# Modulated block: gated recurrence and windowed attention, then convolutional gated feed-forward

A Trainium2 kernel in raw Bass, and a series of changes to it. Each change is traced through the code, then its result is given.

The kernel runs in blocks: `setup_block` normalises and modulates the input, `mixer_block` loops over 8 head pairs, `merge_block` mixes the results, and `ffn_block` applies a convolutional gated feed-forward in three groups. Weights arrive by DMA from the sync engine, and the scalar engine writes the high part and the vector engine the low part of each block in `raw` for the matmuls on the tensor engine. In the mixer seven weight blocks a turn share the three slots of `raw`; `raw_in` counts 16 for each load into a slot, and `w_lo` counts the finished splits that free one. Each engine runs its own program, and within a block explicit semaphores order the hand-overs. `dve_step` orders the vector engine's own dependent steps, with a fixed count `STEPS` for each turn.

## The inputs

The reference program's inputs, by name, type and shape:

~~~text
x: float32 [1, 1024, 1024]
c: float32 [1, 1024]
ctx: float32 [1, 256, 1024]
c_ctx: float32 [1024]
w_mod: float32 [1, 1024, 6144]
b_mod: float32 [1, 6144]
norm_mix_g: float32 [1, 1024]
norm_ffn_g: float32 [1, 1024]
w_in: float32 [1, 1024, 7168]
lru_conv_w: float32 [1, 4, 1024]
lru_conv_b: float32 [1, 1024]
lru_wa: float32 [1, 2, 8, 128, 128]
lru_ba: float32 [1, 2, 1024]
lru_wx: float32 [1, 2, 8, 128, 128]
lru_bx: float32 [1, 2, 1024]
lru_lambda: float32 [1, 2, 1024]
q_norm_g: float32 [1, 64]
k_norm_g: float32 [1, 64]
na_rpb: float32 [1, 16, 15, 31]
w_rnn_out: float32 [1, 1024, 1024]
w_na_out: float32 [1, 1024, 1024]
w_out: float32 [1, 1024, 1024]
w_up: float32 [1, 1024, 5632]
ffn_conv_w: float32 [1, 3, 5632]
ffn_conv_b: float32 [1, 5632]
w_down: float32 [1, 2816, 1024]
~~~

## The kernel

This version passes the check below. Parts that the changes do not touch are left out, as marked.

~~~python
from contextlib import ExitStack
import numpy as np
import concourse.bass as bass
from concourse import mybir
F32 = mybir.dt.float32
F32R = mybir.dt.float32r
ALU = mybir.AluOpType
ACT = mybir.ActivationFunctionType
AX_X = mybir.AxisListType.X
P = 128
D = 1024
KC = D // P
T = 1024
C = 256
N = C + T
GW = 64
HD = 64
PAIRS = KC
NT = T // P
NCT = C // P
WIN = 8
FF = 2816
FC = FF // P
GROUPS = (8, 7, 7)
UP_UNITS = 2 * FC
FF_UNITS = UP_UNITS + KC * len(GROUPS)
EPS = 1e-6
NEG = -1e30
HALF = 512
assert sum(GROUPS) == FC
KEY_ROW0 = [min(max(2 * t - WIN // 2, 0), 2 * NT - WIN) for t in range(NT)]
KEY_ROWS = [9 if 2 <= t <= 5 else 8 for t in range(NT)]
BIAS_ROW0 = [KEY_ROW0[t] - 2 * t + WIN - 1 for t in range(NT)]
BIAS_ROWS = 14
def three_passes(pe, out, w_hi, w_lo, x_hi, x_lo, chunks):
    last = None
    for k in range(chunks):
# ... lines 38 to 41 left out
def build(nc, xT, ctxT, svec, w_mod, b_mod, gains, w_fm, w_qkv, lru_w, lru_p, qk_g, rpb,
          w_mix, w_ff, ffn_p, consts, neg_row, outT, yr_d, yn_d, smr_d, smn_d, bias_d):
    with ExitStack() as top:
        def sem(name):
            return top.enter_context(nc.semaphore(name))
        def sbuf(stack, name, shape, dt=F32):
            return stack.enter_context(nc.sbuf_tensor(name, shape, dt))
        def psum(stack, name, shape):
            return stack.enter_context(nc.psum_tensor(name, shape, F32))
# ... lines 51 to 68 left out
def setup_block(nc, sem, sbuf, psum, xT, ctxT, svec, w_mod, b_mod, gains, lru_p,
                mod, gain, ones, eps, lrup, decay, xnh, xnl, rpb, bias_d):
    SL = 8
    with ExitStack() as st:
# ... lines 73 to 84 left out
        x_in = [sem(f"a_x_in{k}") for k in range(KC)]
        wm_in = [sem(f"a_wm_in{s}") for s in range(SL)]
        memset_done = sem("a_memset")
        silu_done = sem("a_silu")
        squared = sem("a_squared")
        sq_used = sem("a_sq_used")
        mod_ready = sem("a_mod_ready")
        mod_out = sem("a_mod_out")
        root = sem("a_root")
        scaled = sem("a_scaled")
        hi_done = sem("a_hi")
        dve_step = sem("a_dve_step")
        bias_set = [sem(f"a_bias_set{n}") for n in range(2)]
        lam_abs = sem("a_lam_abs")
        lam_exp = sem("a_lam_exp")
        groups = 6 * KC // SL
        with nc.Block() as block:
            @block.sync
            def _(sp):
# ... lines 104 to 117 left out
                with sp.Fori(1, groups) as g:
                    sp.wait_ge(mod_ready, g)
                    for s in range(SL):
                        sp.dma_start(wm[:, s, :, :], w_mod[bass.ds(g * SL + s, 1)]).then_inc(wm_in[s], 16)
                for lower in range(2):
                    sp.wait_ge(bias_set[lower], 16)
            @block.gpsimd
            def _(pool):
                pool.memset(ones[:, :], 1.0).then_inc(memset_done, 1)
                pool.memset(eps[:, :], EPS).then_inc(memset_done, 1)
            @block.tensor
            def _(pe):
# ... lines 130 to 146 left out
            def _(act):
# ... lines 148 to 157 left out
                act.activation(tmp[:, :], ss[:, :, :].rearrange("p a b -> p (a b)")[:, 0:N], ACT.Sqrt,
                               bias=eps[:, :], scale=1.0 / D).then_inc(root, 1)
                for k in range(KC):
                    act.wait_ge(scaled, k + 1)
# ... lines 162 to 165 left out
            def _(dve):
                steps = [0]
                def then(ins):
                    steps[0] += 1
                    ins.then_inc(dve_step, 1)
                    dve.wait_ge(dve_step, steps[0])
# ... lines 172 to 187 left out
                def mod_group(g):
                    dve.wait_ge(mod_ready, g + 1)
                    return dve.tensor_tensor(mod[:, bass.ds(g * SL, SL), :], mp[:, :, :],
                                             bm[:, bass.ds(g * SL, SL)].unsqueeze(2).broadcast_to([P, SL, 2]),
                                             ALU.add).then_inc(mod_out, 1)
                mod_group(0)
                mod_group(1)
                dve.wait_ge(mod_out, 2)
                for w in range(2):
                    then(dve.scalar_tensor_tensor(gm[:, w, :], mod[:, KC:2 * KC, w], 1.0, gain[:, 0, :],
                                                  ALU.add, ALU.mult))
                dve.wait_ge(root, 1)
                then(dve.reciprocal(rs[:, :], tmp[:, :]))
                then(dve.tensor_scalar(tmp[:, :], ss[:, :, :].rearrange("p a b -> p (a b)")[:, 0:N],
                                       -0.5 / D, -0.5 * EPS, ALU.mult, ALU.add))
                then(dve.tensor_tensor(tmp[:, :], tmp[:, :], rs[:, :], ALU.mult))
                then(dve.tensor_tensor(tmp[:, :], tmp[:, :], rs[:, :], ALU.mult))
                then(dve.scalar_tensor_tensor(rs[:, :], tmp[:, :], 1.5, rs[:, :], ALU.add, ALU.mult))
                for k in range(KC + 1):
                    if k < KC:
                        dve.scalar_tensor_tensor(xs[:, k, 0:C], xs[:, k, 0:C], gm[:, 1, k:k + 1], rs[:, 0:C],
                                                 ALU.mult, ALU.mult)
                        dve.scalar_tensor_tensor(xs[:, k, C:N], xs[:, k, C:N], gm[:, 0, k:k + 1], rs[:, C:N],
                                                 ALU.mult, ALU.mult).then_inc(scaled, 1)
                    if k >= 1:
                        j = k - 1
                        dve.wait_ge(scaled, k)
# ... lines 215 to 222 left out
RAW_SLOT = [0, 1, 2, 0, 1, 2, 1]
RAW_USE = [(0, 2), (0, 3), (0, 2), (1, 2), (1, 3), (1, 2), (2, 3)]
UNITS = 7
F_USES = 21
Q_TILES = NT + NCT
ATT = 2 * NT
def mixer_block(nc, sem, sbuf, psum, w_fm, w_qkv, lru_w, qk_g, bias_d, consts, neg_row,
                eps, lrup, decay, xnh, xnl, yr_d, yn_d, smr_d, smn_d):
    with ExitStack() as st:
# ... lines 232 to 244 left out
        gel = sbuf(st, "gel", [P, T])
        stage = sbuf(st, "stage", [P, HALF])
        kcT = sbuf(st, "kcT", [P, C])
        bias = sbuf(st, "bias", [P, 2, BIAS_ROWS, GW])
        cst = sbuf(st, "cst", [P, P + GW + 2 * NT * HD])
        negr = sbuf(st, "negr", [1, 2 * P + GW])
        gqk = sbuf(st, "gqk", [P, 2, HD])
        sqs = sbuf(st, "sqs", [P, 2, 256])
        ssq = sbuf(st, "ssq", [P, Q_TILES, 4])
        rstd = sbuf(st, "rstd", [P, 2, Q_TILES, 4])
        lw = sbuf(st, "lw", [P, 4, P])
        lp = sbuf(st, "lp", [P, 15])
        stat = sbuf(st, "stat", [P, ATT, 5])
        ysc = sbuf(st, "ysc", [P, ATT, 2])
        qrot, krot, swp = gR[:, 0:T], gI[:, 0:T], gA[:, 0:T]
        qrotT, krotT, qplT = pad[:, 261:261 + T], xc[:, 0:T], h0[:, 0:T]
        prob = [gA[:, 0:832], gR[:, 0:832]]
        probT1 = sbuf(st, "probT1", [P, 7 * P])
        probT = [x[:, 0:7 * P].rearrange("p (a b) -> p a b", b=P) for x in (gI, probT1)]
        ytok = gD[:, HALF:2 * HALF].rearrange("p (a b) -> p a b", b=P)
        yT = gD[:, 0:HALF]
        ident = cst[:, 0:P]
        colmask = cst[:, P:P + GW]
        cosT = cst[:, P + GW:P + GW + NT * HD].rearrange("p (t f) -> p t f", f=HD)
        sinT = cst[:, P + GW + NT * HD:].rearrange("p (t f) -> p t f", f=HD)
# ... lines 270 to 321 left out
        def raw_wait(eng, u, i):
            use, uses = RAW_USE[u]
            eng.wait_ge(raw_in[RAW_SLOT[u]], (i * uses + use + 1) * 16)
        SEGS = ((0, C), (C, C + HALF), (C + HALF, N))
        with nc.Block() as block:
            @block.sync
            def _(sp):
                sp.dma_start(cst[:, :], consts).then_inc(const_in, 16)
                sp.dma_start(negr[:, :], neg_row).then_inc(const_in, 16)
                sp.dma_start(gqk[:, :, :], bass.AP(tensor=qk_g.tensor, offset=0, ap=[[0, P], [HD, 2], [1, HD]]))\
                  .then_inc(const_in, 16)
                def load(u, i):
                    if u in (Q0, Q1, Q2):
                        src = w_qkv[bass.ds(i, 1), :, 1024 * (u - Q0):1024 * (u - Q0) + 1024]
                    else:
                        src = w_fm[bass.ds(i * 4 + (u - 3 if u else 0), 1), :, :]
                    sp.dma_start(raw[:, RAW_SLOT[u], :], src.rearrange("a p c -> (a p) c"))\
                      .then_inc(raw_in[RAW_SLOT[u]], 16)
                for u in (XR, Q0, Q1):
                    load(u, 0)
                sp.wait_ge(w_lo, XR + 1)
                load(Q2, 0)
                def store(dst, i, half, src, done):
                    rows = dst[bass.ds(i, 1), :, :] if half is None else \
                        dst[bass.ds(i, 1), :, HALF * half:HALF * half + HALF]
                    sp.dma_start(rows.rearrange("a p t -> (a p) t"), src).then_inc(done, 16)
                def turn(i, last):
                    sp.wait_ge(bound_done, i * ATT)
                    sp.dma_start(bias[:, :, :, :].rearrange("p h e c -> p h (e c)"),
                                 bias_d[:, bass.ds(i * 2, 2), 1:1 + BIAS_ROWS, :].rearrange("p h e c -> p h (e c)"))\
                      .then_inc(bias_in, 16)
                    sp.wait_ge(f_full, i * F_USES)
                    sp.dma_start(lw[:, :, :].rearrange("p a b -> p (a b)"),
                                 lru_w[bass.ds(i, 1)].rearrange("a p c -> (a p) c")).then_inc(lw_in, 16)
                    def next_block(u, before, n):
                        sp.wait_ge(w_lo, i * UNITS + before + 1)
                        load(u, n)
                    next_block(G, Q0, i)
                    next_block(MR, Q1, i)
                    next_block(MN, G, i)
                    if not last:
                        next_block(XR, Q2, i + 1)
                    sp.wait_ge(yr_ready, i + 1)
                    store(yr_d, i, None, gel[:, :], yr_out)
                    for j, dst in enumerate((smr_d, smr_d, smn_d, smn_d)):
                        sp.wait_ge(f_free, i * F_USES + (17 + j + 1))
                        store(dst, i, j % 2, stage[:, :], stage_out)
                        if not last and j in (1, 3):
                            next_block(*((Q0, MN), (Q1, MR))[j // 2], i + 1)
                    if not last:
                        sp.wait_ge(w_lo, i * UNITS + (UNITS + XR + 1))
                        load(Q2, i + 1)
                    for j in range(2):
                        sp.wait_ge(yt_ready, i * 2 + (j + 1))
                        store(yn_d, i, j, yT, yt_out)
                with sp.Fori(0, PAIRS - 1) as i:
                    turn(i, False)
                turn(PAIRS - 1, True)
                sp.wait_ge(yr_out, PAIRS * 16)
                sp.wait_ge(stage_out, PAIRS * 64)
                sp.wait_ge(yt_out, PAIRS * 32)
            @block.gpsimd
            def _(pool):
                pool.memset(pad[:, :], 0.0).then_inc(set_done, 1)
                pool.memset(ssq[:, :, :], 1.0).then_inc(set_done, 1)
                pool.wait_ge(const_in, 48)
                with pool.Fori(0, PAIRS) as i:
# ... lines 389 to 394 left out
            def _(pe):
                def f_bank(i, j):
                    pe.wait_ge(f_free, i * F_USES + max(j - 1, 0))
                    return f_ps[j % 2]
                def fm(i, j, u, slot, c0, c1):
                    bank = f_bank(i, j)
                    return three_passes(pe, bank[:, 0:c1 - c0], lambda k: fh[:, slot, k, :],
                                        lambda k: fl[:, slot, k, :], lambda k: xnh[:, k, c0:c1],
                                        lambda k: xnl[:, k, c0:c1], KC).then_inc(f_full, 1)
                def fm_block(i, j, u, segs):
                    pe.wait_ge(w_lo, i * UNITS + u + 1)
                    for n, (c0, c1) in enumerate(segs):
                        fm(i, j + n, u, 0 if u in (XR, MR) else 1, c0, c1)
                def q_tile(i, t):
                    c0 = C + P * t if t < NT else P * (t - NT)
                    w0 = 0 if t < NT else P
                    pe.wait_ge(q_free, i * Q_TILES + max(t - 1, 0))
                    last = three_passes(pe, q_ps[t % 2][:, w0:384], lambda k: xnh[:, k, c0:c0 + P],
                                        lambda k: xnl[:, k, c0:c0 + P], lambda k: qh[:, k, w0:384],
# ... lines 414 to 426 left out
                def transposes(i):
                    jobs = [("qp", 0), ("qp", 4), ("qr", 0), ("qr", 4), ("kr", 0), ("kr", 4), ("kc", 0)]
                    for n, (what, t0) in enumerate(jobs):
                        if n == 0:
                            pe.wait_ge(rope_q, i + 1)
                            pe.wait_ge(yr_ready, i + 1)
                            pe.wait_ge(pt_dve, i * ATT)
                            pe.wait_ge(yt_ready, i * 2)
                        if what == "kr" and t0 == 0:
# ... lines 436 to 494 left out
                def y_transposes(i, j):
                    pe.wait_ge(y_done, i * ATT + 8 * j + 8)
                    for b in range(4):
                        last = pe.transpose(t_ps[0][:, P * b:P * b + P], ytok[:, b, :], ident)
                    last.then_inc(yt_full, 1)
# ... lines 500 to 532 left out
            def _(act):
                def split_hi(u, i):
                    raw_wait(act, u, i)
                    if u in (Q0, Q1, Q2):
                        act.wait_ge(q_full, i * Q_TILES)
                    act.copy(hi_parts(u)[0], raw[:, RAW_SLOT[u], :]).then_inc(w_hi, 1)
                def f_evac(i, j, out, func, **kw):
                    act.wait_ge(f_full, i * F_USES + j + 1)
                    return act.activation(out, f_ps[j % 2][:, 0:out.shape[1]], func, **kw).then_inc(f_free, 1)
                def q_evac(i, t):
                    w0 = 0 if t < NT else P
                    act.wait_ge(q_full, i * Q_TILES + t + 1)
                    act.copy(qkv[:, t, w0:384], q_ps[t % 2][:, w0:384])
                    act.wait_ge(sq_used, i * Q_TILES + max(t - 1, 0))
                    act.activation(sqs[:, t % 2, w0:256], q_ps[t % 2][:, w0:256], ACT.Square).then_inc(q_free, 1)
# ... lines 548 to 561 left out
                def root(i, d):
                    act.wait_ge(one_minus, 2 * i + d + 1)
                    act.activation(gD[:, :], gD[:, :], ACT.Sqrt).then_inc(rooted, 1)
                def tr_evac(i, n):
                    act.wait_ge(tr_full, i * 7 + n + 1)
                    dst = {0: qplT[:, 0:HALF], 2: qrotT[:, 0:HALF], 4: krotT[:, 0:HALF], 6: kcT[:, :]}[n]
                    act.copy(dst, t_ps[0][:, 0:dst.shape[1]]).then_inc(tr_act, 1)
                def soft(i, u):
                    rows = KEY_ROWS[u // 2] * GW
                    b = (f_ps if u % 2 == 0 else q_ps)[1]
                    act.wait_ge(bound_done, i * ATT + u + 1)
                    act.activation(prob[u % 2][:, 0:rows], prob[u % 2][:, 0:rows], ACT.Exp,
                                   bias=stat[:, u, 2:3], accum_out=stat[:, u, 3:4])
                    act.activation(prob[u % 2][:, 576:832], b[:, GW:GW + C], ACT.Exp,
                                   bias=stat[:, u, 2:3], accum_out=stat[:, u, 4:5]).then_inc(exp_done, 1)
                def probT_evac(i, u):
                    act.wait_ge(pt_full, i * ATT + u + 1)
                    if u >= 2:
                        act.wait_ge(pv_done, i * ATT + u - 1)
                    if KEY_ROWS[u // 2] == 9:
                        act.copy(probT[u % 2][0:GW, 4, :], t_ps[1][0:GW, 0:P])
                    act.copy(probT[u % 2][:, 5:7, :], t_ps[1][:, P:3 * P].rearrange("p (a b) -> p a b", b=P))\
                       .then_inc(pt_act, 1)
                def y_evac(i, j):
                    act.wait_ge(yt_full, i * 2 + j + 1)
                    act.wait_ge(yt_out, i * 32 + j * 16)
                    act.copy(yT, t_ps[0][:, :]).then_inc(yt_ready, 1)
                act.wait_ge(set_done, 2)
                for u in (XR, Q0, Q1, Q2):
                    split_hi(u, 0)
                def turn(i, last):
                    f_evac(i, 0, pad[:, 2:2 + C], ACT.Copy)
                    f_evac(i, 1, pad[:, 261:261 + HALF], ACT.Copy)
                    f_evac(i, 2, pad[:, 261 + HALF:261 + T], ACT.Copy)
                    for t in range(4):
                        q_evac(i, t)
                    act.wait_ge(f_full, i * F_USES)
                    split_hi(G, i)
                    act.wait_ge(yt_out, i * 32)
                    gates(i, 0)
                    q_evac(i, 4)
                    decays(i, 0)
                    q_evac(i, 5)
                    root(i, 0)
                    q_evac(i, 6)
                    gates(i, 1)
                    q_evac(i, 7)
                    decays(i, 1)
                    split_hi(MR, i)
                    q_evac(i, 8)
                    q_evac(i, 9)
                    root(i, 1)
                    act.wait_ge(sq_used, i * Q_TILES + Q_TILES)
                    act.activation(rstd[:, 0, :, :], ssq[:, :, :], ACT.Sqrt, bias=eps[:, :], scale=1.0 / HD)\
                       .then_inc(rms_root, 1)
                    act.wait_ge(yr_out, i * 16)
                    f_evac(i, 15, gel[:, 0:HALF], ACT.Gelu_apprx_tanh)
                    f_evac(i, 16, gel[:, HALF:T], ACT.Gelu_apprx_tanh)
                    act.wait_ge(f_full, i * F_USES + 17)
                    split_hi(MN, i)
                    for j in range(4):
                        act.wait_ge(stage_out, i * 64 + j * 16)
                        act.wait_ge(f_full, i * F_USES + 17 + j + 1)
                        act.activation(stage[:, :], f_ps[(17 + j) % 2][:, :], ACT.Sigmoid)\
                           .then_inc(f_free, 1)
                        if j == 1:
                            for n in (0, 2, 4, 6):
                                tr_evac(i, n)
                            if not last:
                                split_hi(XR, i + 1)
                    soft(i, 0)
                    soft(i, 1)
                    for u in range(ATT):
                        probT_evac(i, u)
                        if u + 2 < ATT:
                            soft(i, u + 2)
                        if not last and u in (1, 3, 5):
                            split_hi((Q0, Q1, Q2)[u // 2], i + 1)
                        if u % 8 == 7:
                            y_evac(i, u // 8)
# ... lines 642 to 645 left out
            def _(dve):
                def split_lo(u, i, n):
                    raw_wait(dve, u, i)
                    dve.wait_ge(w_hi, i * UNITS + u + 1)
                    hi, lo = hi_parts(u)
                    dve.tensor_tensor(lo, raw[:, RAW_SLOT[u], :], hi.bitcast(F32), ALU.subtract).then_inc(w_lo, 1)
                steps = [0]
                def then(ins):
                    steps[0] += 1
                    ins.then_inc(dve_step, 1)
                    dve.wait_ge(dve_step, base[0] + steps[0])
# ... lines 657 to 674 left out
                def head_squares(i, t):
                    g0 = 0 if t < NT else 2
                    dve.wait_ge(q_free, i * Q_TILES + t + 1)
                    dve.tensor_reduce(ssq[:, t, g0:4], sqs[:, t % 2, HD * g0:256].rearrange("p (g f) -> p g f", f=HD),
                                      AX_X, ALU.add).then_inc(sq_used, 1)
                def gated_input(i, d):
                    dve.wait_ge(f_free, i * F_USES + 9 + 6 * d)
                    then(dve.tensor_tensor(gI[:, :], gI[:, :], xc[:, :], ALU.mult))
                def complement(i, d):
                    dve.wait_ge(decayed, 4 * i + 2 * d + 2)
                    dve.scalar_tensor_tensor(gD[:, :], gD[:, :], 1.0, gR[:, :], ALU.add, ALU.mult)\
                       .then_inc(one_minus, 1)
                def scan(i, d):
                    dve.wait_ge(rooted, 2 * i + d + 1)
                    then(dve.tensor_tensor(gI[:, :], gI[:, :], gD[:, :], ALU.mult))
                    if d == 0:
                        dve.tensor_tensor_scan(h0[:, :], gA[:, :], gI[:, :], 0.0, ALU.mult, ALU.add)\
                           .then_inc(gates_free, 1)
                    else:
                        then(dve.tensor_tensor_scan(gI[:, C - 1::-1], gA[:, C - 1::-1], gI[:, C - 1::-1], 0.0,
                                                    ALU.mult, ALU.add))
                        then(dve.tensor_tensor_scan(gI[:, N - 1:C - 1:-1], gA[:, N - 1:C - 1:-1],
                                                    gI[:, N - 1:C - 1:-1], gI[:, 0:1], ALU.mult, ALU.add))
                        last = dve.tensor_tensor(h0[:, C:N], h0[:, C:N], gI[:, C:N], ALU.add)
                        then(last)
                def rnn_out(i):
                    dve.wait_ge(f_free, i * F_USES + 17)
                    dve.tensor_tensor(gel[:, :], gel[:, :], h0[:, C:N], ALU.mult).then_inc(yr_ready, 1)
                def head_norm(i, col, tiles, g):
                    x = qkv[:, 0:tiles, P * col:P * col + P].rearrange("p t (h f) -> p t h f", f=HD)
                    then(dve.tensor_tensor(x, x, ssq[:, 0:tiles, 2 * col:2 * col + 2].unsqueeze(3)
                                           .broadcast_to([P, tiles, 2, HD]), ALU.mult))
                    gb = g.unsqueeze(1).unsqueeze(1).broadcast_to([P, tiles, 2, HD])
                    then(dve.tensor_tensor(x, x, gb, ALU.mult))
                def rotate(i, col, out, done):
                    o4 = out.rearrange("p (t h f) -> p t h f", h=2, f=HD)
                    s4 = swp.rearrange("p (t h f) -> p t h f", h=2, f=HD)
                    x = qkv[:, 0:NT, P * col:P * col + P].rearrange("p t (h f) -> p t h f", f=HD)
                    dve.tensor_tensor(o4, x, cosT.unsqueeze(2).broadcast_to([P, NT, 2, HD]), ALU.mult)
                    for h in range(2):
                        for b in range(2):
                            xs = x[:, :, h, :].rearrange("p t (a b f) -> p t a b f", a=2, b=2)[:, :, :, 1 - b, :]
                            sn = sinT.rearrange("p t (a b f) -> p t a b f", a=2, b=2)[:, :, :, b, :]
                            so = s4[:, :, h, :].rearrange("p t (a b f) -> p t a b f", a=2, b=2)[:, :, :, b, :]
                            last = dve.tensor_tensor(so, xs, sn, ALU.mult)
                    then(last)
                    dve.tensor_tensor(out, out, swp, ALU.add).then_inc(done, 1)
                def tr_evac(i, n):
                    dve.wait_ge(tr_full, i * 7 + n + 1)
                    dst = {1: qplT, 3: qrotT, 5: krotT}[n][:, HALF:T]
                    dve.tensor_copy(dst, t_ps[1][:, :]).then_inc(tr_dve, 1)
                def bound(i, u):
# ... lines 727 to 729 left out
                    e = BIAS_ROW0[t] - 1
                    dve.wait_ge(qk_done, i * ATT + u + 1)
                    dve.tensor_reduce(stat[:, u, 1:2], b[:, GW:GW + C], AX_X, ALU.max)
                    if rows == 9:
# ... lines 734 to 748 left out
                def probT_evac(i, u):
                    dve.wait_ge(pt_full, i * ATT + u + 1)
                    if u >= 2:
                        dve.wait_ge(pv_done, i * ATT + u - 1)
                    dve.tensor_copy(probT[u % 2][:, 0:4, :].rearrange("p a b -> p (a b)"), t_ps[0][:, :])\
                       .then_inc(pt_dve, 1)
                def y_out(i, u):
                    t, h = u // 2, u % 2
                    dve.wait_ge(exp_done, i * ATT + u + 1)
                    then(dve.tensor_tensor(ysc[:, u, 0:1], stat[:, u, 3:4], stat[:, u, 4:5], ALU.add))
                    then(dve.reciprocal(ysc[:, u, 1:2], ysc[:, u, 0:1]))
                    dve.wait_ge(pv_done, i * ATT + u + 1)
                    if u % 8 == 0:
                        dve.wait_ge(yt_full, i * 2 + u // 8)
                    dve.tensor_scalar(ytok[:, t % 4, HD * h:HD * h + HD], o_ps[u % 2][:, 0:HD], ysc[:, u, 1:2],
                                      None, ALU.mult).then_inc(y_done, 1)
                dve.wait_ge(const_in, 48)
                then(dve.tensor_scalar(gqk[:, 0, :], gqk[:, 0, :], HD ** -0.5, None, ALU.mult))
# ... lines 767 to 769 left out
                def turn(i, last):
                    base[0] = 1 + i * STEPS
                    steps[0] = 0
                    conv(i)
                    for t in range(4):
                        head_squares(i, t)
                    split_lo(G, i, 4)
                    gated_input(i, 0)
                    head_squares(i, 4)
                    complement(i, 0)
                    head_squares(i, 5)
                    scan(i, 0)
                    head_squares(i, 6)
                    gated_input(i, 1)
                    head_squares(i, 7)
                    complement(i, 1)
                    split_lo(MR, i, 5)
                    head_squares(i, 8)
                    head_squares(i, 9)
                    scan(i, 1)
                    dve.wait_ge(rms_root, i + 1)
                    rt, v = rstd[:, 0, :, :], ssq[:, :, :]
                    then(dve.reciprocal(rt, rt))
                    dve.tensor_scalar(v, v, -0.5 / HD, -0.5 * EPS, ALU.mult, ALU.add)
                    then(dve.tensor_tensor(rstd[:, 1, :, :], rt, rt, ALU.mult))
                    then(dve.tensor_tensor(v, v, rstd[:, 1, :, :], ALU.mult))
                    then(dve.scalar_tensor_tensor(v, v, 1.5, rt, ALU.add, ALU.mult))
                    head_norm(i, 0, NT, gqk[:, 0, :])
                    rotate(i, 0, qrot, rope_q)
                    rnn_out(i)
                    split_lo(MN, i, 6)
                    head_norm(i, 1, Q_TILES, gqk[:, 1, :])
                    dve.wait_ge(rope_q, i + 1)
                    rotate(i, 1, krot, rope_k)
                    for n in (1, 3, 5):
                        tr_evac(i, n)
                    if not last:
                        split_lo(XR, i + 1, 0)
                    dve.wait_ge(bias_done, 2 * i + 2)
                    bound(i, 0)
                    bound(i, 1)
                    for u in range(ATT):
                        probT_evac(i, u)
                        if u + 2 < ATT:
                            bound(i, u + 2)
                        y_out(i, u)
                        if not last and u in (1, 3, 5):
                            split_lo((Q0, Q1, Q2)[u // 2], i + 1, 0)
                    assert steps[0] == STEPS, steps[0]
                with dve.Fori(0, PAIRS - 1) as i:
                    turn(i, False)
                turn(PAIRS - 1, True)
STEPS = 3 + 1 + 6 + 1 + 1 + 1 + 4 + 1 + 3 + 3 + ATT * 4 + 8
def merge_block(nc, sem, sbuf, psum, xT, w_mix, mod, x1, yr_d, yn_d, smr_d, smn_d):
    with ExitStack() as st:
        raw = sbuf(st, "raw_c", [P, 2, 1024])
        wh = sbuf(st, "wh_c", [P, 2, KC, P], F32R)
        wl = sbuf(st, "wl_c", [P, 2, KC, P], F32R)
        ah = [sbuf(st, f"ah{n}", [P, KC, T], F32R) for n in range(2)]
        al = [sbuf(st, f"al{n}", [P, KC, T], F32R) for n in range(2)]
        aux = sbuf(st, "aux", [P, 2, T])
        ys = sbuf(st, "ys", [P, 2, T])
# ... lines 832 to 842 left out
        with nc.Block() as block:
            @block.sync
            def _(sp):
                for n in range(2):
                    sp.dma_start(raw[:, n, :], w_mix[n]).then_inc(raw_in[n], 16)
                with sp.Fori(0, units // 2 - 1) as r:
                    for b in range(2):
                        sp.wait_ge(w_lo, r * 2 + b + 1)
                        sp.dma_start(raw[:, b, :], w_mix[bass.ds(r * 2 + b + 2, 1)].rearrange("a p c -> (a p) c"))\
                          .then_inc(raw_in[b], 16)
# ... lines 853 to 865 left out
            def _(pe):
                for ph in range(3):
# ... lines 868 to 872 left out
                    with pe.Fori(0, KC // 2) as r:
                        for b in range(2):
                            n = r * 2 + (KC * ph + b)
                            pe.wait_ge(w_lo, n + 1)
                            for half in range(2):
                                if ph > 0:
# ... lines 879 to 887 left out
                def w_split(n, b):
                    act.wait_ge(raw_in[b], (n // 2) * 16 + 16 if isinstance(n, int) else (n - b) * 8 + 16)
                    act.copy(flat(wh, b), raw[:, b, :]).then_inc(w_hi, 1)
                def y_split(n):
                    act.wait_ge(ys_in[n % 2], (n // 2) * 16 + 16)
                    act.copy(ah[n // KC][:, n % KC, :], ys[:, n % 2, :]).then_inc(y_hi, 1)
# ... lines 894 to 905 left out
                def w_split(n, b):
                    dve.wait_ge(w_hi, n + 1)
                    dve.wait_ge(raw_in[b], (n // 2) * 16 + 16 if isinstance(n, int) else (n - b) * 8 + 16)
                    dve.tensor_tensor(flat(wl, b), raw[:, b, :], flat(wh, b).bitcast(F32), ALU.subtract)\
                       .then_inc(w_lo, 1)
                def y_split(n):
                    dve.wait_ge(y_hi, n + 1)
                    dve.wait_ge(ys_in[n % 2], (n // 2) * 16 + 16)
                    dve.tensor_tensor(al[n // KC][:, n % KC, :], ys[:, n % 2, :],
                                      ah[n // KC][:, n % KC, :].bitcast(F32), ALU.subtract).then_inc(y_lo, 1)
# ... lines 916 to 963 left out
def ffn_block(nc, sem, sbuf, psum, w_ff, ffn_p, mod, gain, ones, eps, x1, outT):
    with ExitStack() as st:
# ... lines 966 to 997 left out
        with nc.Block() as block:
            @block.sync
            def _(sp):
# ... lines 1001 to 1008 left out
                with sp.Fori(0, KC) as m:
                    sp.wait_ge(free, m * 2 + (2 * KC * (len(GROUPS) - 1) + 2))
                    sp.dma_start(outT[bass.ds(m, 1)].rearrange("a p t -> (a p) t"),
                                 x1[:, bass.ds(m, 1), :].rearrange("p a t -> p (a t)")).then_inc(stored, 16)
                sp.wait_ge(stored, 16 * KC)
            @block.tensor
            def _(pe):
# ... lines 1016 to 1022 left out
                for g, pairs in enumerate(GROUPS):
                    u0, j0, d0 = starts[g]
                    with pe.Fori(0, pairs) as j:
                        for b, bank in enumerate((pa, pg)):
                            pe.wait_ge(w_lo, j * 2 + (u0 + b + 1))
                            pe.wait_ge(conved, j * 2 + (2 * j0 + b) if j0 else j * 2 + b * 0)
                            for half in range(2):
                                cols = slice(HALF * half, HALF * half + HALF)
# ... lines 1031 to 1033 left out
                            last.then_inc(used, 1)
                    pe.wait_ge(h_lo, j0 + pairs)
                    with pe.Fori(0, KC // 2) as r:
                        for b in range(2):
                            pe.wait_ge(w_lo, r * 2 + (d0 + b + 1))
                            for half in range(2):
                                cols = slice(HALF * half, HALF * half + HALF)
                                back = 2 * KC * g + 2 * b + half - 3
                                pe.wait_ge(free, r * 4 + max(back, 0) if back >= 0 or b == 0 else r * 4)
                                three_passes(pe, pd[:, 2 * b + half, :], lambda k: wh[:, b, k, :],
                                                    lambda k: wl[:, b, k, :], lambda k: hh[:, k, cols],
                                                    lambda k: hl[:, k, cols], pairs).then_inc(full, 1)
            @block.scalar
            def _(act):
                def w_split(n, b):
                    act.wait_ge(raw_in[b], (n // 2) * 16 + 16 if isinstance(n, int) else (n - b) * 8 + 16)
                    act.copy(flat(wh, b), raw[:, b, :]).then_inc(w_hi, 1)
                w_split(0, 0)
                w_split(1, 1)
                for k in range(KC):
                    if k >= 2:
                        act.wait_ge(sq_used, k - 1)
                    act.activation((ca if k % 2 == 0 else cg)[:, :], x1[:, k, :], ACT.Square).then_inc(squared, 1)
                act.wait_ge(sq_used, KC)
                act.activation(ca[:, :], pd[:, 0:2, :].rearrange("p a b -> p (a b)"), ACT.Sqrt,
                               bias=eps[:, :], scale=1.0 / D).then_inc(root, 1)
                for k in range(KC):
                    act.wait_ge(scaled, k + 1)
                    act.activation(xh[:, k, :], (pa if k % 2 == 0 else pg)[:, :], ACT.Identity,
                                   bias=mod[:, 3 * KC + k, 0:1]).then_inc(hi_done, 1)
                act.wait_ge(fp_in, 16)
                for g, pairs in enumerate(GROUPS):
                    u0, j0, d0 = starts[g]
                    with act.Fori(0, pairs) as j:
                        for b, (bank, out) in enumerate(((pa, ca), (pg, cg))):
                            act.wait_ge(used, j * 2 + (2 * j0 + b + 1))
                            if b == 0:
                                act.wait_ge(h_lo, j + j0)
                            if b == 0:
                                act.wait_ge(taps_in, j + (j0 + 1))
                            act.activation(out[:, :], bank[:, :], ACT.Identity, bias=fps[:, 4 * b + 3:4 * b + 4],
                                           scale=fps[:, 4 * b + 1:4 * b + 2]).then_inc(centre, 1)
                            w_split(j * 2 + (u0 + b + 2), b)
                        act.wait_ge(conved, j * 2 + (2 * j0 + 1))
                        act.activation(ca[:, :], ca[:, :], ACT.Silu).then_inc(silu_done, 1)
                    turns = KC // 2 - (g == len(GROUPS) - 1)
                    with act.Fori(0, turns) as r:
                        for b in range(2):
                            act.wait_ge(full, r * 4 + (2 * KC * g + 2 * b + 2))
                            w_split(r * 2 + (d0 + b + 2), b)
            @block.vector
            def _(dve):
                def w_split(n, b):
                    dve.wait_ge(w_hi, n + 1)
                    dve.wait_ge(raw_in[b], (n // 2) * 16 + 16 if isinstance(n, int) else (n - b) * 8 + 16)
                    dve.tensor_tensor(flat(wl, b), raw[:, b, :], flat(wh, b).bitcast(F32), ALU.subtract)\
                       .then_inc(w_lo, 1)
                w_split(0, 0)
                w_split(1, 1)
                dve.scalar_tensor_tensor(gm[:, :], mod[:, 4 * KC:5 * KC, 0], 1.0, gain[:, 1, :], ALU.add, ALU.mult)\
                   .then_inc(gm_done, 1)
                dve.wait_ge(gm_done, 1)
                dve.wait_ge(root, 1)
                dve.reciprocal(cg[:, :], ca[:, :]).then_inc(rstd_done, 1)
                dve.wait_ge(rstd_done, 1)
                dve.tensor_scalar(ca[:, :], pd[:, 0:2, :].rearrange("p a b -> p (a b)"), -0.5 / D, -0.5 * EPS,
                                  ALU.mult, ALU.add).then_inc(rstd_done, 1)
                dve.wait_ge(rstd_done, 2)
                for n in range(2):
                    dve.tensor_tensor(ca[:, :], ca[:, :], cg[:, :], ALU.mult).then_inc(rstd_done, 1)
                    dve.wait_ge(rstd_done, 3 + n)
                dve.scalar_tensor_tensor(cg[:, :], ca[:, :], 1.5, cg[:, :], ALU.add, ALU.mult).then_inc(rstd_done, 1)
                dve.wait_ge(rstd_done, 5)
                for k in range(KC + 1):
                    if k < KC:
                        if k >= 2:
                            dve.wait_ge(lo_done, k - 1)
                        dve.scalar_tensor_tensor((pa if k % 2 == 0 else pg)[:, :], x1[:, k, :], gm[:, k:k + 1],
                                                 cg[:, :], ALU.mult, ALU.mult).then_inc(scaled, 1)
                    if k >= 1:
                        j = k - 1
                        dve.wait_ge(hi_done, k)
                        dve.scalar_tensor_tensor(xl[:, j, :], (pa if j % 2 == 0 else pg)[:, :],
                                                 mod[:, 3 * KC + j, 0:1], xh[:, j, :].bitcast(F32),
                                                 ALU.add, ALU.subtract).then_inc(lo_done, 1)
                dve.wait_ge(fp_in, 16)
                for g, pairs in enumerate(GROUPS):
                    u0, j0, d0 = starts[g]
                    with dve.Fori(0, pairs) as j:
                        dve.wait_ge(centre, j * 2 + 2 * j0)
                        dve.tensor_scalar(fps[:, :], fp[:, bass.ds(j + j0, 1), :].rearrange("p a b -> p (a b)"),
                                          1.0, None, ALU.mult).then_inc(taps_in, 1)
                        dve.wait_ge(taps_in, j + (j0 + 1))
                        for b, (bank, out) in enumerate(((pa, ca), (pg, cg))):
                            tap = lambda k: fps[:, 4 * b + k:4 * b + k + 1]
                            dve.wait_ge(centre, j * 2 + (2 * j0 + b + 1))
                            dve.scalar_tensor_tensor(out[:, 1:T], bank[:, 0:T - 1], tap(0), out[:, 1:T],
                                                     ALU.mult, ALU.add).then_inc(conv_step, 1)
                            dve.wait_ge(conv_step, j * 2 + (2 * j0 + b + 1))
                            dve.scalar_tensor_tensor(out[:, 0:T - 1], bank[:, 1:T], tap(2), out[:, 0:T - 1],
                                                     ALU.mult, ALU.add).then_inc(conved, 1)
                            w_split(j * 2 + (u0 + b + 2), b)
                        dve.wait_ge(conved, j * 2 + (2 * j0 + 2))
                        dve.wait_ge(silu_done, j + (j0 + 1))
                        dve.tensor_tensor(ca[:, :], ca[:, :], cg[:, :], ALU.mult).then_inc(gated, 1)
                        dve.wait_ge(gated, j + (j0 + 1))
                        dve.tensor_scalar(hh[:, bass.ds(j, 1), :].rearrange("p a t -> p (a t)"), ca[:, :],
                                          1.0, None, ALU.mult).then_inc(h_hi, 1)
                        dve.wait_ge(h_hi, j + (j0 + 1))
                        dve.tensor_tensor(hl[:, bass.ds(j, 1), :].rearrange("p a t -> p (a t)"), ca[:, :],
                                          hh[:, bass.ds(j, 1), :].rearrange("p a t -> p (a t)").bitcast(F32),
                                          ALU.subtract).then_inc(h_lo, 1)
                    def down(n, m, b, more):
                        for half in range(2):
                            cols = slice(HALF * half, HALF * half + HALF)
                            out = x1[:, bass.ds(m, 1), cols].rearrange("p a c -> p (a c)")
                            dve.wait_ge(full, m * 2 + (2 * KC * g + half + 1))
# ... lines 1151 to 1183 left out
def kernel(**inputs):
# ... lines 1185 to 1221 left out
    aps = {k: nc.dram_tensor(k, v.shape, mybir.dt.from_np(v.dtype), kind="ExternalInput").ap()
           for k, v in arrays.items()}
    aps["outT"] = nc.dram_tensor("outT", (KC, P, T), F32, kind="ExternalOutput").ap()
    for k in ("yr_d", "yn_d", "smr_d", "smn_d"):
        aps[k] = nc.dram_tensor(k, (KC, P, T), F32, kind="Internal").ap()
    aps["bias_d"] = nc.dram_tensor("bias_d", (P, 2 * PAIRS, 16, GW), F32, kind="Internal").ap()
# ... lines 1228 to 1232 left out
~~~

## The check

Each version is built for the chip and then run in the instruction-level simulator with its race detector on. The run must end, and the outputs must be finite and agree with the reference within bounds. A version can fail by a data race (a PSUM bank conflict among them), a semaphore race, a deadlock, NaN or inf, wrong values, a read of memory that it has not written, or a refusal by the build. The simulator fills memory that was never written with NaN and refuses most reads of bytes that still belong to an earlier tile.

## Change 1, to the kernel above

~~~diff
--- before.py
+++ after.py
@@ -91,6 +91,7 @@
         mod_ready = sem("a_mod_ready")
         mod_out = sem("a_mod_out")
         root = sem("a_root")
+        rstd_done = sem("a_rstd")
         scaled = sem("a_scaled")
         hi_done = sem("a_hi")
         dve_step = sem("a_dve_step")
@@ -197,12 +198,8 @@
                     then(dve.scalar_tensor_tensor(gm[:, w, :], mod[:, KC:2 * KC, w], 1.0, gain[:, 0, :],
                                                   ALU.add, ALU.mult))
                 dve.wait_ge(root, 1)
-                then(dve.reciprocal(rs[:, :], tmp[:, :]))
-                then(dve.tensor_scalar(tmp[:, :], ss[:, :, :].rearrange("p a b -> p (a b)")[:, 0:N],
-                                       -0.5 / D, -0.5 * EPS, ALU.mult, ALU.add))
-                then(dve.tensor_tensor(tmp[:, :], tmp[:, :], rs[:, :], ALU.mult))
-                then(dve.tensor_tensor(tmp[:, :], tmp[:, :], rs[:, :], ALU.mult))
-                then(dve.scalar_tensor_tensor(rs[:, :], tmp[:, :], 1.5, rs[:, :], ALU.add, ALU.mult))
+                dve.reciprocal(rs[:, :], tmp[:, :]).then_inc(rstd_done, 1)
+                dve.wait_ge(rstd_done, 1)
                 for k in range(KC + 1):
                     if k < KC:
                         dve.scalar_tensor_tensor(xs[:, k, 0:C], xs[:, k, 0:C], gm[:, 1, k:k + 1], rs[:, 0:C],
@@ -251,7 +248,6 @@
         gqk = sbuf(st, "gqk", [P, 2, HD])
         sqs = sbuf(st, "sqs", [P, 2, 256])
         ssq = sbuf(st, "ssq", [P, Q_TILES, 4])
-        rstd = sbuf(st, "rstd", [P, 2, Q_TILES, 4])
         lw = sbuf(st, "lw", [P, 4, P])
         lp = sbuf(st, "lp", [P, 15])
         stat = sbuf(st, "stat", [P, ATT, 5])
@@ -367,7 +363,7 @@
                         sp.wait_ge(f_free, i * F_USES + (17 + j + 1))
                         store(dst, i, j % 2, stage[:, :], stage_out)
                         if not last and j in (1, 3):
-                            next_block(*((Q0, MN), (Q1, MR))[j // 2], i + 1)
+                            next_block(*((Q1, MR), (Q0, MN))[j // 2], i + 1)
                     if not last:
                         sp.wait_ge(w_lo, i * UNITS + (UNITS + XR + 1))
                         load(Q2, i + 1)
@@ -612,7 +608,7 @@
                     q_evac(i, 9)
                     root(i, 1)
                     act.wait_ge(sq_used, i * Q_TILES + Q_TILES)
-                    act.activation(rstd[:, 0, :, :], ssq[:, :, :], ACT.Sqrt, bias=eps[:, :], scale=1.0 / HD)\
+                    act.activation(ssq[:, :, :], ssq[:, :, :], ACT.Sqrt, bias=eps[:, :], scale=1.0 / HD)\
                        .then_inc(rms_root, 1)
                     act.wait_ge(yr_out, i * 16)
                     f_evac(i, 15, gel[:, 0:HALF], ACT.Gelu_apprx_tanh)
@@ -788,12 +784,7 @@
                     head_squares(i, 9)
                     scan(i, 1)
                     dve.wait_ge(rms_root, i + 1)
-                    rt, v = rstd[:, 0, :, :], ssq[:, :, :]
-                    then(dve.reciprocal(rt, rt))
-                    dve.tensor_scalar(v, v, -0.5 / HD, -0.5 * EPS, ALU.mult, ALU.add)
-                    then(dve.tensor_tensor(rstd[:, 1, :, :], rt, rt, ALU.mult))
-                    then(dve.tensor_tensor(v, v, rstd[:, 1, :, :], ALU.mult))
-                    then(dve.scalar_tensor_tensor(v, v, 1.5, rt, ALU.add, ALU.mult))
+                    then(dve.reciprocal(ssq[:, :, :], ssq[:, :, :]))
                     head_norm(i, 0, NT, gqk[:, 0, :])
                     rotate(i, 0, qrot, rope_q)
                     rnn_out(i)
@@ -819,7 +810,7 @@
                 with dve.Fori(0, PAIRS - 1) as i:
                     turn(i, False)
                 turn(PAIRS - 1, True)
-STEPS = 3 + 1 + 6 + 1 + 1 + 1 + 4 + 1 + 3 + 3 + ATT * 4 + 8
+STEPS = 1 + 6 + 1 + 1 + 1 + 4 + 1 + 3 + 3 + ATT * 4 + 8
 def merge_block(nc, sem, sbuf, psum, xT, w_mix, mod, x1, yr_d, yn_d, smr_d, smn_d):
     with ExitStack() as st:
         raw = sbuf(st, "raw_c", [P, 2, 1024])
@@ -1096,14 +1087,6 @@
                 dve.wait_ge(root, 1)
                 dve.reciprocal(cg[:, :], ca[:, :]).then_inc(rstd_done, 1)
                 dve.wait_ge(rstd_done, 1)
-                dve.tensor_scalar(ca[:, :], pd[:, 0:2, :].rearrange("p a b -> p (a b)"), -0.5 / D, -0.5 * EPS,
-                                  ALU.mult, ALU.add).then_inc(rstd_done, 1)
-                dve.wait_ge(rstd_done, 2)
-                for n in range(2):
-                    dve.tensor_tensor(ca[:, :], ca[:, :], cg[:, :], ALU.mult).then_inc(rstd_done, 1)
-                    dve.wait_ge(rstd_done, 3 + n)
-                dve.scalar_tensor_tensor(cg[:, :], ca[:, :], 1.5, cg[:, :], ALU.add, ALU.mult).then_inc(rstd_done, 1)
-                dve.wait_ge(rstd_done, 5)
                 for k in range(KC + 1):
                     if k < KC:
                         if k >= 2:
~~~

The change drops the refinement steps after ACT.Sqrt and reciprocal in all three norms, computes the head norm in place in ssq, lowers STEPS by three, and swaps the order in which Q1 and Q0 are loaded for the next turn. Two things are to be checked: whether the unrefined reciprocal square roots stay within the output bounds, and whether each next_block load waits for the last reader of its raw slot.

All three norms still run `ACT.Sqrt` with `bias=eps[:, :]` and then `dve.reciprocal`. The removed lines are one Newton step in each, r·(1.5 − 0.5·(s/D + EPS)·r²) with HD for D in the head norm, which returns r when r is exact. The Trainium skill's page "ScalarE: Activation LUTs" gives 58 ULP as sqrt's largest error measured over [1,2), about 7e-6 relative, and 165 ULP for exp, which `soft` uses unrefined. By that measure the error left is smaller than one the kernel already carries. In place, `ssq` is ordered: ACT waits for all 10 `sq_used` of the turn, DVE waits for `rms_root`, and `head_squares` rewrites it after `head_norm`. Four `then` calls become one, which matches `STEPS` less 3.

Q1 shares slot 2 with MR, and Q0 shares slot 1 with MN. The swapped calls wait for `w_lo` at 7i+6 and 7i+7, the counts of `split_lo(MR, i, 5)` and `split_lo(MN, i, 6)`. `split_lo` itself waits for `w_hi`, so both readers of the slot have finished. ACT issues `split_hi(MN, i)` before the stage loop, so neither wait needs a later load.

Verdict: it passes the check.

Result: the version passed the check.

## Change 2, on top of change 1

~~~diff
--- before.py
+++ after.py
@@ -253,7 +253,7 @@
         stat = sbuf(st, "stat", [P, ATT, 5])
         ysc = sbuf(st, "ysc", [P, ATT, 2])
         qrot, krot, swp = gR[:, 0:T], gI[:, 0:T], gA[:, 0:T]
-        qrotT, krotT, qplT = pad[:, 261:261 + T], xc[:, 0:T], h0[:, 0:T]
+        qrotT, krotT, qplT = pad[:, 0:T], xc[:, 0:T], h0[:, 0:T]
         prob = [gA[:, 0:832], gR[:, 0:832]]
         probT1 = sbuf(st, "probT1", [P, 7 * P])
         probT = [x[:, 0:7 * P].rearrange("p (a b) -> p a b", b=P) for x in (gI, probT1)]
@@ -335,8 +335,6 @@
                       .then_inc(raw_in[RAW_SLOT[u]], 16)
                 for u in (XR, Q0, Q1):
                     load(u, 0)
-                sp.wait_ge(w_lo, XR + 1)
-                load(Q2, 0)
                 def store(dst, i, half, src, done):
                     rows = dst[bass.ds(i, 1), :, :] if half is None else \
                         dst[bass.ds(i, 1), :, HALF * half:HALF * half + HALF]
~~~

The change places qrotT at columns 0 to T of pad instead of starting at column 261, and removes the load of Q2 for pair 0 that preceded the turns. Two things are to be checked: whether raw_in[0] reaches the count that split_hi(Q2, 0) waits for, and whether the columns of pad that conv needs as zero hold zero in every turn.

`split_hi(Q2, 0)` calls `raw_wait`, and Q2 has slot 0 and `RAW_USE` (1, 2), so it waits for `raw_in[0]` at (0·2+1+1)·16 = 32. Before the turns the sync engine now loads only XR, Q0 and Q1, which gives slot 0 a count of 16. ACT therefore stops in `for u in (XR, Q0, Q1, Q2)` with `w_hi` at 3. Each `split_lo` waits for `w_hi` at its own index plus one, so `w_lo` cannot pass 3.

In turn 0 the sync engine passes `next_block(G, Q0, i)` at 2 and `next_block(MR, Q1, i)` at 3. `next_block(MN, G, i)` then needs `w_lo` at 5. The next load into slot 0, XR for pair 1, stands behind that wait. The sync engine waits for a split that ACT cannot reach, and ACT waits for a load that the sync engine cannot issue: a closed circle.

The move of `qrotT` plays no part. `tr_evac` writes those columns of `pad` only inside a turn, and ACT is stopped before its first turn.

Verdict: it deadlocks.

Result: the version deadlocked.

~~~text
DeadlockException: Deadlock detected!
simulate(): machine quiescent with 42 timeline(s) still parked — deadlock:
  core 0 I-1736: parked on SemWait { wait: SyncWait { sync_type: semaphore, id: 132, ant_name: Some("b_raw_in0"), wait_mode: sem_ge_imm, wait_value: Some(32), wait_reg: None }, receive_overhead_ns: 4 }
  core 0 I-2395: parked on SemWait { wait: SyncWait { sync_type: semaphore, id: 132, ant_name: Some("b_raw_in0"), wait_mode: sem_ge_imm, wait_value: Some(32), wait_reg: None }, receive_overhead_ns: 11 }
  core 0 I-6080: parked on SemWait { wait: SyncWait { sync_type: semaphore, id: 136, ant_name: Some("b_w_lo"), wait_mode: sem_ge_reg, wait_value: None, wait_reg: Some("SP_tmp_520") }, receive_overhead_ns: 0 }
[cut]
~~~

## Change 3, to the kernel above

~~~diff
--- before.py
+++ after.py
@@ -1096,14 +1096,6 @@
                 dve.wait_ge(root, 1)
                 dve.reciprocal(cg[:, :], ca[:, :]).then_inc(rstd_done, 1)
                 dve.wait_ge(rstd_done, 1)
-                dve.tensor_scalar(ca[:, :], pd[:, 0:2, :].rearrange("p a b -> p (a b)"), -0.5 / D, -0.5 * EPS,
-                                  ALU.mult, ALU.add).then_inc(rstd_done, 1)
-                dve.wait_ge(rstd_done, 2)
-                for n in range(2):
-                    dve.tensor_tensor(ca[:, :], ca[:, :], cg[:, :], ALU.mult).then_inc(rstd_done, 1)
-                    dve.wait_ge(rstd_done, 3 + n)
-                dve.scalar_tensor_tensor(cg[:, :], ca[:, :], 1.5, cg[:, :], ALU.add, ALU.mult).then_inc(rstd_done, 1)
-                dve.wait_ge(rstd_done, 5)
                 for k in range(KC + 1):
                     if k < KC:
                         if k >= 2:
~~~

The change removes the refinement of the reciprocal square root in ffn_block, so cg holds the plain reciprocal of the ACT.Sqrt result and rstd_done is incremented once. Two things are to be checked: whether cg is accurate enough for the output bounds, and whether every reader of cg and every later writer of ca and pd is still ordered after the accesses that remain.

After the change `cg` is `dve.reciprocal` of `ca`, and `ca` is `ACT.Sqrt` of pd/D + EPS. The removed lines compute cg·(1.5 − 0.5·(pd/D + EPS)·cg²), a Newton step that returns an exact `cg` unchanged, so the quantity stays the same. The Trainium skill's page "ScalarE: Activation LUTs" puts the largest sqrt error measured over [1,2) at 58 ULP, about 7e-6 relative, against 165 ULP for exp. `soft` in the mixer uses `ACT.Exp` unrefined, so by that measure the remaining error is below one the kernel already carries.

The reciprocal increments `rstd_done` to 1, and `dve.wait_ge(rstd_done, 1)` stands before the loop whose `scalar_tensor_tensor` reads `cg`. ACT overwrites `ca` and `cg` in the groups only after `act.wait_ge(scaled, k + 1)` has reached 8, which is after the reciprocal and all eight reads of `cg`. ACT's Sqrt is now the reader of `pd` here. The tensor engine's down products wait for `h_lo`, which the vector engine raises after it has passed `dve.wait_ge(root, 1)`. Every remaining access is ordered.

Verdict: it passes the check.

Result: the version passed the check.

## Change 4, to the kernel above

~~~diff
--- before.py
+++ after.py
@@ -367,10 +367,7 @@
                         sp.wait_ge(f_free, i * F_USES + (17 + j + 1))
                         store(dst, i, j % 2, stage[:, :], stage_out)
                         if not last and j in (1, 3):
-                            next_block(*((Q0, MN), (Q1, MR))[j // 2], i + 1)
-                    if not last:
-                        sp.wait_ge(w_lo, i * UNITS + (UNITS + XR + 1))
-                        load(Q2, i + 1)
+                            next_block(*((Q1, MR), (Q0, MN))[j // 2], i + 1)
                     for j in range(2):
                         sp.wait_ge(yt_ready, i * 2 + (j + 1))
                         store(yn_d, i, j, yT, yt_out)
~~~

The change swaps the order in which the sync engine loads Q1 and Q0 for the next pair, and removes the load of Q2 for the next pair from turn. Two things are to be checked: whether each swapped next_block waits on w_lo for the block that last held its raw slot, and whether raw_in[0] reaches the count that split_hi(Q2, i + 1) waits for.

Q1 uses slot 2 after MR, and Q0 uses slot 1 after MN. `next_block(Q1, MR)` waits for `w_lo` at 7i+6 and `next_block(Q0, MN)` for 7i+7, the counts that `split_lo(MR, i, 5)` and `split_lo(MN, i, 6)` raise. The slots differ and each has its own `raw_in`, so the swap keeps every count and frees each slot before its load.

Slot 0 carries XR and Q2, two loads a pair. XR and Q2 of pair 0 give 32, and turn 0's `next_block(XR, Q2, i + 1)` gives 48. In ACT's turn 0, at u = 5, `split_hi(Q2, 1)` waits for (1·2+1+1)·16 = 64.

The sync engine, past its stage stores, waits for `yt_ready` at 1. ACT raises that in `y_evac(0, 0)`, at u = 7, behind the stopped split. The next slot 0 load is XR for pair 2, in the sync engine's turn 1, behind the `yt_ready` wait. ACT waits for the sync engine and the sync engine waits for ACT; DVE stops at the same 64 in `split_lo`.

Verdict: it deadlocks.

Result: the version deadlocked.

~~~text
DeadlockException: Deadlock detected!
simulate(): machine quiescent with 7 timeline(s) still parked — deadlock:
  Core 0: SP waits for ACT, ACT waits for SP.
  The program has branches, so an instruction said to be still to come may never run.
  Core 0: SP is stuck at I-597 (DMACopy, kernel.py:347): b_yt_ready (Sem172) is 0 and must be >= 1. ACT I-2087 (TensorCopy, kernel.py:585) would add 1, but comes 15 instructions after I-2065, where ACT is stuck; 3 more instructions would add to it.
  Core 0: ACT is stuck at I-2065 (EventSemaphore, just before kernel.py:535): b_raw_in0 (Sem131) is 48 and must be >= 64. SP I-551 (DMACopy, kernel.py:338) adds 16 on each pass of its loop, and SP is stuck in that loop at I-597.
[cut]
~~~
